# A change to a kernel

A Trainium2 kernel in raw Bass. Each change is traced through the code before it is run; then its result is given, and at the end why.

## The inputs

From the reference program:

~~~python
D_MODEL = 2048
BATCH = 1
SEQ = 256
DEPTH = 1
ATTN_HEAD_DIM = 128
ATTN_HEADS = D_MODEL // ATTN_HEAD_DIM
ATTN_WIDTH = ATTN_HEADS * ATTN_HEAD_DIM
MOBA_BLOCK = 256
MOBA_TOPK = 3
QUERY_CHUNK = 32
SSM_EXPAND = 2
SSM_INNER = SSM_EXPAND * D_MODEL
SSM_HEAD_DIM = 64
SSM_HEADS = SSM_INNER // SSM_HEAD_DIM
SSM_GROUPS = 8
SSM_STATE = 128
SSM_CONV = 4
SSM_CHUNK = 128
SSM_CONV_DIM = SSM_INNER + 2 * SSM_GROUPS * SSM_STATE
N_BRANCHES = 2
D_FF = 4 * D_MODEL
IN_SPLITS = (ATTN_WIDTH, ATTN_WIDTH, ATTN_WIDTH, SSM_INNER, SSM_CONV_DIM, SSM_HEADS, N_BRANCHES * D_MODEL)
IN_COLS = 3 * ATTN_WIDTH + SSM_INNER + SSM_CONV_DIM + SSM_HEADS + N_BRANCHES * D_MODEL
EPS = 1e-6
NEG_INF = -1e30
kernel_name = "hybrid_moba_ssd_gated_block"
_drawn_inputs = setup_inputs
def setup_inputs(seed: int = 0) -> dict:
    key = jax.random.key(seed)
    ks = jax.random.split(key, 18)
    f32 = jnp.float32
    def normal(k, shape, scale):
        return jax.random.normal(k, shape, f32) * scale
    x = normal(ks[0], (BATCH, SEQ, D_MODEL), 1.0)
    mix_norm_w = 1.0 + normal(ks[1], (DEPTH, D_MODEL), 0.02)
    w_in = normal(ks[2], (DEPTH, D_MODEL, IN_COLS), D_MODEL ** -0.5)
    q_norm_w = 1.0 + normal(ks[3], (DEPTH, ATTN_HEAD_DIM), 0.02)
    k_norm_w = 1.0 + normal(ks[4], (DEPTH, ATTN_HEAD_DIM), 0.02)
    conv_w = normal(ks[5], (DEPTH, SSM_CONV, SSM_CONV_DIM), SSM_CONV ** -0.5)
    conv_b = normal(ks[6], (DEPTH, SSM_CONV_DIM), 0.01)
    dt0 = jnp.exp(jax.random.uniform(ks[7], (DEPTH, SSM_HEADS), f32, math.log(1e-3), math.log(1e-1)))
    dt_bias = dt0 + jnp.log(-jnp.expm1(-dt0))
    a_log = jnp.log(jax.random.uniform(ks[8], (DEPTH, SSM_HEADS), f32, 1.0, 16.0))
    d_skip = 1.0 + normal(ks[9], (DEPTH, SSM_HEADS), 0.02)
    ssm_norm_w = 1.0 + normal(ks[10], (DEPTH, SSM_INNER), 0.02)
    w_attn_out = normal(ks[11], (DEPTH, ATTN_WIDTH, D_MODEL), ATTN_WIDTH ** -0.5)
    w_ssm_out = normal(ks[12], (DEPTH, SSM_INNER, D_MODEL), SSM_INNER ** -0.5)
    w_out = normal(ks[13], (DEPTH, D_MODEL, D_MODEL), D_MODEL ** -0.5)
    mlp_norm_w = 1.0 + normal(ks[14], (DEPTH, D_MODEL), 0.02)
    w_up = normal(ks[15], (DEPTH, D_MODEL, D_FF), D_MODEL ** -0.5)
    w_down = normal(ks[16], (DEPTH, D_FF, D_MODEL), D_FF ** -0.5)
    return {"x": x, "mix_norm_w": mix_norm_w, "w_in": w_in, "q_norm_w": q_norm_w, "k_norm_w": k_norm_w,
            "conv_w": conv_w, "conv_b": conv_b, "dt_bias": dt_bias, "a_log": a_log, "d_skip": d_skip,
            "ssm_norm_w": ssm_norm_w, "w_attn_out": w_attn_out, "w_ssm_out": w_ssm_out, "w_out": w_out,
            "mlp_norm_w": mlp_norm_w, "w_up": w_up, "w_down": w_down}
def setup_inputs(seed=0):
    import zlib
    import numpy as np
    out = dict(_drawn_inputs(seed))
    spreads = {}
    factors = {'mix_norm_w': 3.267,
     'q_norm_w': 8.0,
     'k_norm_w': 8.0,
     'conv_b': 7.886,
     'd_skip': 200.0,
     'ssm_norm_w': 16.128,
     'mlp_norm_w': 10.126}
    for name, (base, spread) in spreads.items():
        noise = np.random.default_rng([zlib.crc32(name.encode()), seed]).standard_normal(out[name].shape)
        drawn = base * np.exp(spread * noise) if base else spread * noise
        out[name] = __import__('jax').numpy.asarray(drawn.astype(out[name].dtype))
    for name, factor in factors.items():
        out[name] = (out[name] * factor).astype(out[name].dtype)
    return out
~~~

## The kernel

This version passes the check below. Parts that the changes do not touch are left out, as marked.

~~~python
import concourse.bass as bass
from concourse import mybir
from contextlib import ExitStack
D = 2048
T = 256
P = 128
NTOK = T // P
HD = 128
NH = D // HD
INNER = 2 * D
SHD = 64
SNH = INNER // SHD
GROUPS = 8
HG = SNH // GROUPS
GW = INNER // GROUPS
NST = 128
EPS = 1e-6
Q0, K0, V0 = 0, D, 2 * D
# ... lines 19 to 21 left out
GATE0 = DT0 + SNH
COLS = 512
KT = D // P
UK = 2
US = KT // UK
# ... lines 27 to 29 left out
B_QKV = 0
B_CONV = 12
B_SSD = 24
B_GATE = 40
B_SSM = 44
B_OUT = 52
B_MLP = 56
def build(nc, x, mix_norm_w, w_in, q_norm_w, k_norm_w, conv_w, conv_b, dt_bias, a_log, d_skip, ssm_norm_w,
# ... lines 38 to 41 left out
    u16 = mybir.dt.uint16
# ... lines 43 to 45 left out
    x, w_in, w_attn_out, w_ssm_out = x[0], w_in[0], w_attn_out[0], w_ssm_out[0]
    w_out, w_up, w_down, out = w_out[0], w_up[0], w_down[0], out[0]
    ctx = ExitStack()
    with ctx:
        BASE = 16512
        KB = 1024
        at = {"RAW": 0, "HI": 16 * KB, "LO": 32 * KB, "A": 48 * KB, "B": 80 * KB, "C": 112 * KB, "D": 144 * KB,
              "E": 164 * KB, "W": 180 * KB}
        def sb(name, region, off, shape, dt=f32):
            return nc.alloc_sbuf_tensor_at(name, shape, dt, offset=BASE + at[region] + off)
# ... lines 56 to 58 left out
        xT_hi = sb("xT_hi", "A", 0, [P, KT, T], f32r)
        xT_lo = sb("xT_lo", "A", 16 * KB, [P, KT, T], f32r)
# ... lines 61 to 64 left out
        sT_lo = sb("sT_lo", "B", 0, [P, 2 * KT, T], f32r)
        hT_hi = sb("hT_hi", "B", 0, [P, KT, T], f32r)
        hT_lo = sb("hT_lo", "B", 16 * KB, [P, KT, T], f32r)
        q_st = sb("q_st", "C", 0, [P, NTOK, COLS])
        k_st = sb("k_st", "C", 4 * KB, [P, NTOK, COLS])
        v_st = sb("v_st", "C", 8 * KB, [P, NTOK, COLS])
# ... lines 71 to 76 stand in the diff
        dist_i = sb("dist_i", "C", 24 * KB + 4608, [P, 3 * P], i32)
        xs = sb("xs", "C", 0, [P, GROUPS, NTOK, GW])
        sT_hi = sb("sT_hi", "C", 0, [P, 2 * KT, T], f32r)
# ... lines 80 to 84 left out
        BT = sb("BT", "D", 0, [P, GROUPS, T])
        CT = sb("CT", "D", 8 * KB, [P, GROUPS, T])
# ... lines 87 to 96 left out
        M = sb("M", "W", 0, [P, HG, P])
# ... lines 98 to 102 left out
        CTg = sb("CTg", "W", 19 * KB, [P, T])
        cb01 = sb("cb01", "W", 20 * KB, [P, P])
# ... lines 105 to 111 stand in the diff
        m_half = sb("m_half", "W", 4 * KB, [P, 2, NTOK, COLS], u16)
        m_tiles = sb("m_tiles", "W", 12 * KB, [P, 2, NTOK * 4, P], u16)
# ... lines 114 to 120 left out
        def small(name, shape, dt=f32):
# ... lines 122 to 124 left out
            t = sb(name, "W", woff[0], shape, dt)
# ... lines 126 to 131 left out
        NPAR = 306
        par = small("par", [P, NPAR])
        MIX_C, MLP_C, SSM_C, CB_C, QN_C, KN_C, CW_C = 0, 16, 32, 64, 112, 113, 114
# ... lines 135 to 151 left out
        eac = small("eac", [P, SNH])
        cw = small("cw", [P, 4, 4])
# ... lines 154 to 160 stand in the diff
        assert BASE + at["W"] + woff[0] <= 229344, (woff[0], 229344 - BASE - at["W"])
# ... lines 162 to 166 left out
        ps = [ctx.enter_context(nc.psum_tensor(f"ps{i}", [P, 512], f32)) for i in range(8)]
        SETS = [(ps[0], ps[1]), (ps[2], ps[3]), (ps[4], ps[5])]
        def sem(name):
            return ctx.enter_context(nc.semaphore(name))
# ... lines 171 to 177 left out
        set_free = [sem(f"set_free{k}") for k in range(3)]
# ... lines 179 to 184 left out
        const_ready = sem("const_ready")
# ... lines 186 to 210 left out
        qk_sum = sem("qk_sum")
# ... lines 212 to 219 stand in the diff
        expd = sem("expd")
# ... lines 221 to 249 left out
        y_mm = sem("y_mm")
# ... lines 251 to 254 left out
        yz_done = sem("yz_done")
        ysq_done = sem("ysq_done")
# ... lines 257 to 264 stand in the diff
        m_ready = sem("m_ready")
# ... lines 266 to 292 left out
        def fp(ap):
            return ap.bitcast(f32)
        def halves(ap):
            return ap.bitcast(u16).rearrange("p (n a) -> p a n", a=2)
# ... lines 297 to 301 left out
        def heads(ap, n):
            return ap.rearrange("p (h d) -> p h d", h=n)
        def later(n):
            return not (isinstance(n, int) and n == 0)
# ... lines 306 to 311 stand in the diff
                    sp.wait_ge(m_joined, j)
                sp.dma_start_transpose(m_tiles[:, a, :, :], m_half[:, a, :, :].rearrange("p t n -> p (t n)")) \
                    .then_inc(m_turned, 16)
            def h_turn(j, a):
                sp.wait_ge(h_halved, j + 1)
                if j:
                    sp.wait_ge(h_joined, j)
                else:
                    sp.wait_ge(m_joined, 3)
                sp.dma_start_transpose(m_tiles[:, a, :, :], h_half[:, a, :, :].rearrange("p t n -> p (t n)")) \
                    .then_inc(h_turned, 16)
            def r_turn(n, a):
                sp.wait_ge(r_halved, n + 1)
                if n:
                    sp.wait_ge(f_joined, n)
                sp.dma_start_transpose(f_half[:, a, :, :], r_half[:, a, :, :].rearrange("p t n -> p (t n)")) \
                    .then_inc(r_turned, 16)
            def c_turn(m, a):
                sp.wait_ge(c_halved, m + 1)
                if m:
                    sp.wait_ge(c_joined, m)
                sp.dma_start_transpose(c_tiles[:, a, :, :], c_half[:, a, :, :].rearrange("p t n -> p (t n)")) \
                    .then_inc(c_turned, 16)
# ... lines 335 to 341 stand in the diff
                    sp.dma_start(raw[s % SLOTS][:, :, :], src.rearrange("(k p) n -> p k n", p=P)) \
                        .then_inc(raw_in[s % SLOTS], 16)
                    if turn is not None and s >= US - 2:
                        r_turn(turn, s - US + 2)
                    if m is not None and s in (2, 3):
# ... lines 347 to 352 stand in the diff
            for kk in range(UK):
                sp.dma_start(raw[0][:, kk, :], w_in[kk * P:(kk + 1) * P, Q0:Q0 + COLS]) \
                    .then_inc((half_in, raw_in[0])[kk], 16)
            for s in range(1, SLOTS):
# ... lines 357 to 359 left out
                sp.dma_start(x_in[:, :, s * COLS:(s + 1) * COLS],
                             x[:, s * COLS:(s + 1) * COLS].rearrange("(t p) n -> p t n", p=P)) \
# ... lines 362 to 376 stand in the diff
                if later(n):
                    sp.wait_ge(seg_raw, n)
                else:
                    sp.wait_ge(arows_stored, 32)
# ... lines 381 to 383 left out
            def ssd_loads(j1):
# ... lines 385 to 391 left out
                load_block(B_SSD + 4 * j1 - 1, w_attn_out, 0, j1 * COLS - COLS)
# ... lines 393 to 403 stand in the diff
                for u in range(4):
                    load_block(B_MLP + 8 * q + u, w_up, 0, q * D + u * COLS, turn=4 * q + u - 1 if u else None)
                for d in range(4):
                    load_block(B_MLP + 8 * q + 4 + d, w_down, q * D, d * COLS, turn=4 * q + 3 if d == 0 else None)
            for d in range(3):
                sp.wait_ge(set_free[d % 2], 41 + d // 2)
# ... lines 410 to 417 left out
        def _(pe):
            mm = nc.tensor.matmul
            def transpose(dst, src):
                return nc.tensor.transpose(dst, src, ident[:, :])
# ... lines 422 to 488 left out
            def at_pv(n, hh, g):
                def f():
                    pe.wait_ge(probT_ready, n + 1)
                    if hh == 0:
                        pe.wait_ge(set_free[2], g + 1)
# ... lines 494 to 498 left out
            def attention(g):
                n0 = 4 * g
# ... lines 501 to 507 stand in the diff
                    put(6 * hh + 4, at_pv(n0 + hh, hh, g))
                return a
            def at_scores(n, hh):
                def f():
                    if later(n):
                        pe.wait_ge(aT_lo_done, n)
# ... lines 514 to 529 stand in the diff
                pe.wait_ge(xT_lo_done, 6)
                nc.tensor.transpose(ps[4][:, 0:CW_C - MLP_C], prow[0:CW_C - MLP_C, 0, :],
                                    ident[0:CW_C - MLP_C, 0:CW_C - MLP_C])
                for i in range(2):
                    last = nc.tensor.transpose(ps[4][:, 128 * (i + 1):128 * (i + 1) + 96], prow[0:96, 1 + i, :],
                                               ident[0:96, 0:96])
                last.then_inc(par_T, 1)
            def dt_matmuls():
# ... lines 538 to 542 left out
                for kt in range(1, KT):
                    last = mm(ps[6][:, 0:T], dtw_hl[:, kt, :], xT_hi[:, kt, :], start=False, stop=(kt == KT - 1))
                last.then_inc(dt_mm, 1)
            def dt_transposes():
                pe.wait_ge(dtT_ready, 1)
                for t in range(NTOK):
                    last = transpose(ps[7][:, t * P:(t + 1) * P], dtT[:, t * P:(t + 1) * P])
                last.then_inc(dt_back, 1)
            def decay_matmuls():
# ... lines 552 to 557 left out
                for c in range(NTOK):
                    last = mm(ps[6][0:SNH, T + c * P:T + (c + 1) * P], la[:, c, :], tri_mid[:, :], start=True,
                              stop=True)
                last.then_inc(dec_mm, 1)
# ... lines 562 to 564 left out
            a = {s: [x_transposes(XLEAD + s)] for s in range(1, US - XLEAD)}
            a[6] = [par_transposes]
# ... lines 567 to 580 stand in the diff
            with pe.Fori(2, 4) as g:
                qkv_group(g)
            def conv_T():
                pe.wait_ge(set_free[1], 10)
                pe.wait_ge(c_out, 7)
                for c in range(4):
                    for t in range(NTOK):
                        o = (c % 2) * T + t * P
                        last = transpose(ps[4 + c // 2][:, o:o + P], c_st[:, t, c * P:(c + 1) * P])
                last.then_inc(c_T, 1)
            def conv_back(m):
                def f():
                    pe.wait_ge(c_silu, m + 1)
                    if isinstance(m, int) and m == 4:
                        pe.wait_ge(set_free[2], 4)
                    else:
                        pe.wait_ge(c_out, m - 4)
                    for t in range(NTOK):
                        for c in range(4):
                            last = transpose(ps[4 + t][:, c * P:(c + 1) * P], cacc[:, c, t * P:(t + 1) * P])
# ... lines 601 to 609 stand in the diff
            stream(B_CONV + 4, 0, 6, xT_hi, xT_lo)
# ... lines 611 to 625 left out
            def ssd_y(n, c, g):
                def f():
# ... lines 628 to 631 left out
                    for hh in range(HG):
                        last = mm(ps[6][:, hh * SHD:(hh + 1) * SHD], M[:, hh, :], xf[:, hh, :], start=True,
# ... lines 634 to 649 left out
            def ssd_blocks(j):
# ... lines 651 to 654 left out
                stream(b + 3, 1, 11 + 2 * j, aT_hi, aT_lo, after=ssd_after(4 * j + 3, 1, 2 * j + 1))
# ... lines 656 to 676 stand in the diff
                    for t in range(NTOK):
                        o = (c % 2) * T + t * P
                        last = transpose(ps[4 + c // 2][:, o:o + P], m_st[:, t, c * P:(c + 1) * P])
                last.then_inc(m_T, 1)
            stream(B_SSM, 0, 20, sT_hi, sT_lo, ready=lambda s: pe.wait_ge(sT_lo_done, 2 * s + 2))
            stream(B_SSM + 1, 1, 20, sT_hi, sT_lo, kt0=KT, ready=lambda s: pe.wait_ge(sT_lo_done, KT + 2 * s + 2))
# ... lines 683 to 688 left out
            def h_transposes(j):
                def f():
                    pe.wait_ge(set_free[j % 2], 25 + j // 2)
                    ba = 6 if j % 2 == 0 else 4
                    if j == 3:
                        pe.wait_ge(gT_lo_done, 5)
                    for c in range(4):
                        for t in range(NTOK):
                            o = (c % 2) * T + t * P
                            last = transpose(ps[ba + c // 2][:, o:o + P],
# ... lines 699 to 733 left out
        def _(act):
# ... lines 735 to 763 left out
                def f(kks=(0, 1)):
                    act.wait_ge(x_T, i + 1)
                    for kk in kks:
                        kt = 2 * i + kk
                        A(xT_hi[:, kt, :], ps[x_bank(i, kk)][:, kk * T:(kk + 1) * T], ACT.Copy,
                          scale=par[:, MIX_C + kt:MIX_C + kt + 1]).then_inc(xT_hi_done, 1)
# ... lines 770 to 785 left out
            def par_copy():
# ... lines 787 to 789 left out
                A(par[:, CW_C + 96:NPAR], ps[4][:, 256:352], ACT.Copy).then_inc(par_ready, 1)
            def evac_qk(g, i, st):
                def f():
                    block_done(B_QKV + 3 * g + i)
# ... lines 794 to 800 stand in the diff
            def evac_v(g):
                def f():
                    block_done(B_QKV + 3 * g + 2)
                    if later(g):
                        act.wait_ge(pv, 4 * g)
# ... lines 806 to 821 stand in the diff
                    act.wait_ge(maxed, 2 * n + 2)
# ... lines 823 to 829 left out
                def f():
                    act.wait_ge(p_T, n + 1)
                    if later(n):
                        act.wait_ge(pv, n)
                    A(probT[:, :], ps[7][:, 0:3 * P], ACT.Copy).then_inc(probT_ready, 1)
                return f
            def at_hi(n):
                def f():
                    act.wait_ge(pv, n + 1)
                    A(aT_hi[:, bass.ds(n, 1), :].rearrange("p a t -> p (a t)"), ps[6][:, 0:T], ACT.Copy) \
                        .then_inc(aT_hi_done, 1)
# ... lines 841 to 843 left out
                def put(step, f):
                    a[step // 8].setdefault(step % 8, []).append(f)
# ... lines 846 to 863 left out
            def dtT_copy():
                act.wait_ge(dt_mm, 1)
                A(dtT[:, :], ps[6][:, 0:T], ACT.Copy).then_inc(dtT_ready, 1)
            def dec_chain():
# ... lines 868 to 872 left out
            def add(d, step, f):
                d.setdefault(step, []).append(f)
# ... lines 875 to 887 stand in the diff
                qkv_group(g)
            def conv_evac(m, k):
                def f():
                    block_done(B_CONV + m)
                    if later(m):
                        act.wait_ge(c_halved, m)
                    A(c_st[:, 0, :], SETS[k][0][:, :], ACT.Copy, scale=rstd1[:, 0:1])
                    A(c_st[:, 1, :], SETS[k][1][:, :], ACT.Copy, scale=rstd1[:, 1:2]).then_inc(set_free[k], 1)
                return f
            def c_halve(m, k, staged):
                def f():
                    act.wait_ge(set_free[k], staged)
                    if later(m):
                        act.wait_ge(c_turned, 32 * m)
                    A(c_half[:, :, :, :].rearrange("p a t n -> p a (t n)"),
                      halves(c_st[:, :, :].rearrange("p t n -> p (t n)")), ACT.Copy).then_inc(c_halved, 1)
# ... lines 904 to 924 left out
                def f():
                    act.wait_ge(c_tap, 12 * m + 12)
                    A(dst, cacc[:, :, :], ACT.Silu).then_inc(c_silu, 1)
                return f
            def conv_out(m):
                def f():
                    act.wait_ge(c_back, m - 3)
                    A(xs[:, bass.ds(m - 4, 1), 0, :].rearrange("p a n -> p (a n)"), ps[4][:, :], ACT.Copy)
                    A(xs[:, bass.ds(m - 4, 1), 1, :].rearrange("p a n -> p (a n)"), ps[5][:, :], ACT.Copy) \
                        .then_inc(c_out, 1)
# ... lines 935 to 956 left out
                def f():
                    act.wait_ge(seg_done, n + 1)
                    A(M[:, :, :], M[:, :, :], ACT.Exp).then_inc(dec_done, 1)
# ... lines 960 to 970 left out
                def f():
                    block_done(b)
                    for t in range(NTOK):
                        i = A(merged[:, t, bass.ds(j * COLS, COLS)], SETS[1][t][:, :], ACT.Sigmoid,
                              scale=rstd1[:, t:t + 1])
                    i.then_inc(set_free[1], 1)
# ... lines 977 to 1002 left out
            def sgate_evac(b, k, j):
                def f():
                    block_done(b)
                    for t in range(NTOK):
                        i = A(sgate[:, t, bass.ds(j * COLS, COLS)], SETS[k][t][:, :], ACT.Sigmoid,
# ... lines 1008 to 1031 stand in the diff
                return f
            def m_halve(j):
                def f():
                    act.wait_ge(m_ready, j + 1)
                    if later(j):
                        act.wait_ge(m_turned, 32 * j)
                    A(m_half[:, :, :, :].rearrange("p a t n -> p a (t n)"),
                      halves(m_st[:, :, :].rearrange("p t n -> p (t n)")), ACT.Copy).then_inc(m_halved, 1)
                return f
            def g_hi(j):
                def f():
                    act.wait_ge(m_joined, j + 1)
                    A(gT_hi[:, bass.ds(4 * j, 4), :], mT[:, :, :], ACT.Copy).then_inc(gT_hi_done, 1)
                return f
            def g_hi_last():
# ... lines 1047 to 1053 stand in the diff
                steps(B_SSM + 2 * j + 1, {2: [g_hi(j - 1)]})
            def reload_x():
                act.wait_ge(m_ready, 4)
                act.dma_start(h[:, :, :], x.rearrange("(t p) n -> p t n", p=P)).then_inc(x_again, 16)
            def h_squares(j):
                def f():
                    act.wait_ge(set_free[j % 2], 25 + j // 2)
                    act.wait_ge(h_sq, 2 * j)
                    for t in range(NTOK):
                        A(zs[:, t, :], h[:, t, j * COLS:(j + 1) * COLS], ACT.Square,
                          accum_out=hss[:, t, j:j + 1]).then_inc(h_sq, 1)
# ... lines 1065 to 1077 left out
                def f():
                    act.wait_ge(h_joined, j + 1)
                    for c in range(4):
                        kt = 4 * j + c
                        A(hT_hi[:, kt, :], mT[:, c, :], ACT.Copy,
                          scale=par[:, MLP_C + kt:MLP_C + kt + 1]).then_inc(hT_hi_done, 1)
# ... lines 1084 to 1109 left out
                def f():
                    act.wait_ge(r_ready, n + 1)
                    if later(n):
                        act.wait_ge(r_turned, 32 * n)
                    A(r_half[:, :, :, :].rearrange("p a t n -> p a (t n)"),
                      halves(r_st[:, :, :].rearrange("p t n -> p (t n)")), ACT.Copy).then_inc(r_halved, 1)
                return f
            def f_hi(n, u):
                def f():
                    act.wait_ge(f_joined, n + 1)
                    A(fT_hi[:, 4 * u:4 * u + 4, :], f_st[:, :, :], ACT.Copy).then_inc(fT_hi_done, 1)
# ... lines 1121 to 1139 left out
        def _(dve):
# ... lines 1141 to 1221 left out
            def dec_chain():
                dve.wait_ge(dec_exp, 1)
                V.tensor_tensor(dtd[:, :], dtd[:, :], dt_[:, 0, :], ALU.mult).then_inc(dt_ready, 1)
            def qk_sums(g, i):
                def f():
# ... lines 1227 to 1232 left out
                    V.tensor_scalar(ssum[:, :], ssum[:, :], 1.0 / HD, EPS, ALU.mult, ALU.add).then_inc(qk_ms, 1)
                return f
            def qk_norm(g, i, st):
                def f():
                    n = 2 * g + i
                    dve.wait_ge(qk_rstd, n + 1)
# ... lines 1239 to 1244 stand in the diff
                    if hh == 0:
# ... lines 1246 to 1248 left out
                    V.scalar_tensor_tensor(prob[:, :], dist[:, :], negslope[:, hh:hh + 1], ps[6][:, 0:3 * P],
                                           ALU.mult, ALU.add).then_inc(biased, 1)
# ... lines 1251 to 1269 left out
                def f():
                    dve.wait_ge(aT_hi_done, n + 1)
                    V.tensor_tensor(aT_lo[:, bass.ds(n, 1), :].rearrange("p a t -> p (a t)"), ps[6][:, 0:T],
                                    fp(aT_hi[:, bass.ds(n, 1), :].rearrange("p a t -> p (a t)")),
                                    ALU.subtract).then_inc(aT_lo_done, 1)
                return f
            def attention(n0, g):
                a = [{} for _ in range(3)]
                slope_group[0] = g
                def put(step, f):
                    a[step // 8].setdefault(step % 8, []).append(f)
# ... lines 1281 to 1285 left out
            def add(d, step, f):
                d.setdefault(step, []).append(f)
# ... lines 1288 to 1300 stand in the diff
            with dve.Fori(2, 4) as g:
# ... lines 1302 to 1363 left out
                def f():
                    dve.wait_ge(cbm_done, n + 1)
                    dve.wait_ge(dec_done, n + 1)
                    V.tensor_tensor(M[:, :, :], M[:, :, :], over(cbm[:, :], 1, HG), ALU.mult) \
                        .then_inc(M_ready, 1)
# ... lines 1369 to 1392 left out
                def f():
                    dve.wait_ge(y_done, g + 1)
                    dve.wait_ge(set_free[0], 11 + g)
                    v = xs[:, bass.ds(g, 1), :, :].rearrange("p a t n -> p (a t) n")
                    V.tensor_tensor(v, v, zs[:, :, :], ALU.mult).then_inc(yz_done, 1)
# ... lines 1398 to 1434 left out
                              6: [y_gated(g + 1, 1)], 7: [y_norm(g + 1), merge_attn(b + 3, j)]})
# ... lines 1436 to 1455 stand in the diff
                    dve.wait_ge(set_free[0], 21 + j)
                    if later(j):
                        dve.wait_ge(m_halved, j)
                    for t in range(NTOK):
                        V.tensor_tensor(m_st[:, t, :], SETS[1][t][:, :], s_half[:, t, :], ALU.add) \
                            .then_inc((m_step, set_free[1])[t], 1)
                    for t in range(NTOK):
                        dve.wait_ge((m_step, set_free[1])[t], (3 * j + 1, 21 + j)[t])
# ... lines 1464 to 1476 left out
            def g_lo(j):
                def f():
                    dve.wait_ge(gT_hi_done, j + 1)
                    V.tensor_tensor(gT_lo[:, bass.ds(4 * j, 4), :], mT[:, :, :], fp(gT_hi[:, bass.ds(4 * j, 4), :]),
                                    ALU.subtract).then_inc(gT_lo_done, 1)
                return f
            def g_lo_last():
                for i in range(2):
# ... lines 1485 to 1491 stand in the diff
                steps(B_SSM + 2 * j + 1, {0: [m_join(j - 1)], 3: [g_lo(j - 1)], 7: [merge_ssm(j)]})
# ... lines 1493 to 1541 left out
                def f():
                    dve.wait_ge(set_free[1], 28 + 4 * q)
                    V.tensor_tensor(r_st[:, :, :], r_st[:, :, :], r_st[:, :, :], ALU.mult).then_inc(r_ready, 1)
# ... lines 1545 to 1556 left out
                def f():
                    dve.wait_ge(fT_hi_done, n + 1)
                    V.tensor_tensor(fT_lo[:, 4 * u:4 * u + 4, :], f_st[:, :, :], fp(fT_hi[:, 4 * u:4 * u + 4, :]),
                                    ALU.subtract).then_inc(fT_lo_done, 1)
# ... lines 1561 to 1597 left out
        def _(pool):
# ... lines 1599 to 1705 left out
            pool.wait_ge(c_out, 8)
# ... lines 1707 to 1724 stand in the diff
                    .then_inc(m_ready, 1)
            pool.wait_ge(hms_done, 1)
            G.tensor_tensor(rstd2[:, :], hs2[:, :], neghalf[:, 0:2], ALU.pow).then_inc(rstd2_ready, 1)
            with pool.Fori(0, 4) as q:
                for u in range(3):
                    pool.wait_ge(set_free[u % 2], 27 + 4 * q + u // 2)
                    G.tensor_tensor(r_st[:, :, :], r_st[:, :, :], r_st[:, :, :], ALU.mult).then_inc(r_ready, 1)
# ... lines 1732 to 1747 left out
~~~

## The check

Each version is built for the chip and then run in the instruction-level simulator with its race detector on. The run must end, and the outputs must be finite and agree with the reference within bounds. A version can fail by a data race, a semaphore race, a deadlock, NaN or inf, wrong values, a read of memory that it has not written, or a refusal by the build. The simulator fills memory that was never written with NaN and refuses most reads of bytes that still belong to an earlier tile. The race detector takes semaphore waits and drains, with what follows from them, as order. Queue order serves between TensorE's matmuls and transposes, except in the row-tile case below; on another engine it does not order a compute instruction's write after an earlier compute instruction's read, whatever the distance. It also counts as data races, when nothing orders them, two engines on one PSUM bank and 32-partition quadrant, reads included; two matmuls from different row tiles of one tiling mode into one bank and quadrant; and two Pool instructions in which different Q7 cores both read or both write the same 16 partitions, the cores being counted from each operand's start partition. A wait on an engine's compute instruction covers its earlier compute instructions. Most reads of SBUF or PSUM bytes last written under another tensor's name are refused, padding included.

## Change 1, to the kernel above

~~~diff
--- before.py
+++ after.py
@@ -71,6 +71,9 @@
         sq = sb("sq", "C", 12 * KB, [P, 8, HD])
         qT = sb("qT", "C", 16 * KB, [P, 4, T])
         kT = sb("kT", "C", 20 * KB, [P, 4, T])
+        q_half = sb("q_half", "E", 0, [P, 2, NTOK, COLS], u16)
+        q_tiles = sb("q_tiles", "E", 4 * KB, [P, 2, NTOK * 4, P], u16)
+        q_turn_st = sb("q_turn_st", "E", 8 * KB, [P, 4, T])
         prob = sb("prob", "C", 24 * KB, [P, 3 * P])
         probT = sb("probT", "C", 24 * KB + 1536, [P, 3 * P])
         dist = sb("dist", "C", 24 * KB + 3072, [P, 3 * P])
@@ -105,7 +108,9 @@
         cbm = sb("cbm", "W", 20 * KB + 512, [P, P])
         dtT = sb("dtT", "W", 0, [P, T])
         la = sb("la", "W", 1 * KB, [P, NTOK, SNH])
-        y_st = [sb(f"y_st{i}", "W", 4 * KB * i, [P, NTOK, GW]) for i in range(2)]
+        y_half = [sb(f"y_half{i}", "W", 4 * KB * i, [P, 2, NTOK, GW], u16) for i in range(2)]
+        y_tiles = [sb(f"y_tiles{i}", "W", 8 * KB + 4 * KB * i, [P, 2, NTOK * 4, P], u16) for i in range(2)]
+        yT = sb("yT", "W", 16 * KB, [P, 4, T])
         blank = sb("blank", "W", 4 * KB, [P, P])
         s_half = sb("s_half", "W", 0, [P, NTOK, COLS])
         m_st = sb("m_st", "W", 8 * KB, [P, NTOK, COLS])
@@ -154,7 +159,6 @@
         cb = small("cb", [P, 4])
         gss = small("gss", [P, 2])
         grs = small("grs", [P, 2])
-        sw = [small(f"sw{i}", [P, 4]) for i in range(2)]
         hss = small("hss", [P, NTOK, 4])
         hs2 = small("hs2", [P, 2])
         rstd2 = small("rstd2", [P, 2])
@@ -212,8 +216,12 @@
         qk_ms = sem("qk_ms")
         qk_rstd = sem("qk_rstd")
         qk_normed = sem("qk_normed")
-        qk_T = sem("qk_T")
-        qkT_ready = sem("qkT_ready")
+        q_halved = sem("q_halved")
+        q_turned = sem("q_turned")
+        q_joined = sem("q_joined")
+        qT_ready = sem("qT_ready")
+        k_T = sem("k_T")
+        kT_ready = sem("kT_ready")
         scores = sem("scores")
         biased = sem("biased")
         maxed = sem("maxed")
@@ -257,8 +265,9 @@
         yms_done = sem("yms_done")
         yrs_done = sem("yrs_done")
         yfin = sem("yfin")
-        y_copied = sem("y_copied")
-        y_T = sem("y_T")
+        y_halved = sem("y_halved")
+        y_turned = [sem(f"y_turned{i}") for i in range(2)]
+        y_joined = sem("y_joined")
         sT_hi_done = sem("sT_hi_done")
         sT_lo_done = sem("sT_lo_done")
         m_step = sem("m_step")
@@ -306,6 +315,12 @@
         block = ctx.enter_context(nc.Block())
         @block.sync
         def _(sp):
+            def q_turn(g, a):
+                sp.wait_ge(q_halved, g + 1)
+                if g:
+                    sp.wait_ge(q_joined, g)
+                sp.dma_start_transpose(q_tiles[:, a, :, :], q_half[:, a, :, :].rearrange("p t n -> p (t n)")) \
+                    .then_inc(q_turned, 16)
             def m_turn(j, a):
                 sp.wait_ge(m_halved, j + 1)
                 if j:
@@ -335,7 +350,20 @@
             def conv_turns(j, s):
                 if s in (0, 1) and 2 <= j <= 12:
                     c_turn(j - 2, s)
-            def load_block(b, w, row0, col0, turn=None, conv=None, m=None, h=None):
+            def y_turn(G, a):
+                sp.wait_ge(y_halved, G + 1)
+                if G > 1:
+                    sp.wait_ge(y_joined, G - 1)
+                else:
+                    sp.wait_ge(ysq_done, 16)
+                sp.dma_start_transpose(y_tiles[G % 2][:, a, :, :], y_half[G % 2][:, a, :, :].rearrange("p t n -> p (t n)")) \
+                    .then_inc(y_turned[G % 2], 16)
+            def gate_turns(jb, s):
+                if jb and s in (0, 1):
+                    y_turn(2 * jb - 2, s)
+                if jb and s in (4, 5):
+                    y_turn(2 * jb - 1, s - 4)
+            def load_block(b, w, row0, col0, gate=None, turn=None, conv=None, q=None, m=None, h=None):
                 for s in range(SLOTS if isinstance(b, int) and b == 0 else 0, US):
                     sp.wait_ge(lo_ready, US * b + s - SLOTS + 1)
                     src = w[bass.ds(row0 + s * UK * P, UK * P), bass.ds(col0, COLS)]
@@ -347,6 +375,10 @@
                         m_turn(m, s - 2)
                     if h is not None and s in (2, 3):
                         h_turn(h, s - 2)
+                    if q is not None and s >= US - 2:
+                        q_turn(q, s - US + 2)
+                    if gate is not None:
+                        gate_turns(gate, s)
                     if conv is not None:
                         conv_turns(conv, s)
             sp.dma_start(prow[0:KT, 3, :], mix_norm_w[0].rearrange("(a b) -> a b", b=P)).then_inc(mix_loaded, 16)
@@ -362,15 +394,15 @@
                     .then_inc(x_loaded[s + 1], 16)
             load_block(B_QKV, w_in, 0, Q0)
             load_block(B_QKV + 1, w_in, 0, K0)
-            load_block(B_QKV + 2, w_in, 0, V0)
+            load_block(B_QKV + 2, w_in, 0, V0, q=0)
             sp.wait_ge(dec_exp, 1)
             for c in range(NTOK):
                 sp.dma_start(arows[c, :, :, :].rearrange("g h l -> (g h) l"), acumT[0:SNH, c * P:(c + 1) * P]) \
                     .then_inc(arows_stored, 16)
-            with sp.Fori(1, 4) as g:
+            for g in range(1, 4):
                 load_block(B_QKV + 3 * g, w_in, 0, Q0 + g * COLS)
                 load_block(B_QKV + 3 * g + 1, w_in, 0, K0 + g * COLS)
-                load_block(B_QKV + 3 * g + 2, w_in, 0, V0 + g * COLS)
+                load_block(B_QKV + 3 * g + 2, w_in, 0, V0 + g * COLS, q=g)
             for m in range(12):
                 load_block(B_CONV + m, w_in, 0, XBC0 + (INNER + m * COLS if m < 4 else (m - 4) * COLS), conv=m)
             def load_rows(n, g, c):
@@ -393,11 +425,13 @@
             ssd_loads(1)
             with sp.Fori(2, 5) as j1:
                 ssd_loads(j1)
-            with sp.Fori(0, 4) as j:
-                load_block(B_GATE + j, w_in, 0, GATE0 + D + j * COLS)
             for j in range(4):
+                load_block(B_GATE + j, w_in, 0, GATE0 + D + j * COLS, gate=j)
+            load_block(B_SSM, w_ssm_out, 0, 0, gate=4)
+            load_block(B_SSM + 1, w_ssm_out, D, 0)
+            for j in range(1, 4):
                 load_block(B_SSM + 2 * j, w_ssm_out, 0, j * COLS)
-                load_block(B_SSM + 2 * j + 1, w_ssm_out, D, j * COLS, m=j - 1 if j else None)
+                load_block(B_SSM + 2 * j + 1, w_ssm_out, D, j * COLS, m=j - 1)
             for j in range(4):
                 load_block(B_OUT + j, w_out, 0, j * COLS, h=j - 2 if j >= 2 else None)
             for q in range(4):
@@ -501,7 +535,8 @@
                 a = [{} for _ in range(3)]
                 def put(step, f):
                     a[step // 8].setdefault(step % 8, []).append(f)
-                put(0, lambda: pe.wait_ge(qkT_ready, 2 * g + 2))
+                put(0, lambda: pe.wait_ge(kT_ready, g + 1))
+                put(0, lambda: pe.wait_ge(qT_ready, g + 1))
                 for hh in range(4):
                     put(6 * hh, at_scores(n0 + hh, hh))
                     put(6 * hh + 2, at_transpose(n0 + hh))
@@ -514,16 +549,15 @@
                     mm(ps[6][:, 0:T], qT[:, hh, P:T], kT[:, hh, :], start=True, stop=True)
                     mm(ps[6][:, T:T + P], qT[:, hh, 0:P], kT[:, hh, 0:P], start=True, stop=True).then_inc(scores, 1)
                 return f
-            def qk_transposes(g):
-                def f():
-                    for i, (st, (ba, bb)) in enumerate(((q_st, SETS[0]), (k_st, SETS[1]))):
-                        pe.wait_ge(qk_normed, 2 * g + i + 1)
-                        pe.wait_ge(set_free[i], g + 1)
-                        for hh in range(4):
-                            for t in range(NTOK):
-                                o = (hh % 2) * T + t * P
-                                last = transpose((ba, bb)[hh // 2][:, o:o + P], st[:, t, hh * HD:(hh + 1) * HD])
-                        last.then_inc(qk_T, 1)
+            def k_transposes(g):
+                def f():
+                    pe.wait_ge(qk_normed, 2 * g + 2)
+                    pe.wait_ge(set_free[1], g + 1)
+                    for hh in range(4):
+                        for t in range(NTOK):
+                            o = (hh % 2) * T + t * P
+                            last = transpose(SETS[1][hh // 2][:, o:o + P], k_st[:, t, hh * HD:(hh + 1) * HD])
+                    last.then_inc(k_T, 1)
                 return f
             def par_transposes():
                 pe.wait_ge(par_loaded, 16 * 7)
@@ -567,14 +601,13 @@
             stream(B_QKV, 0, 0, xT_hi, xT_lo, ready=lambda s: pe.wait_ge(xT_lo_done, 2 * s + 2), after=a, from_unit=1)
             stream(B_QKV + 1, 1, 0, xT_hi, xT_lo, after={0: [dt_matmuls], 1: [dt_transposes]})
             pe.wait_ge(par_ready, 1)
-            stream(B_QKV + 2, 2, 0, xT_hi, xT_lo, after={1: [decay_matmuls], 4: [qk_transposes(0)]})
+            stream(B_QKV + 2, 2, 0, xT_hi, xT_lo, after={1: [decay_matmuls], 4: [k_transposes(0)]})
             pe.wait_ge(dec_exp, 1)
             def qkv_group(g):
                 a = attention(g - 1)
-                a[2].setdefault(4, []).insert(0, qk_transposes(g))
-                pe.wait_ge(qkT_ready, 2 * g - 1)
+                a[2].setdefault(4, []).insert(0, k_transposes(g))
                 stream(B_QKV + 3 * g, 0, g, xT_hi, xT_lo, after=a[0])
-                pe.wait_ge(qkT_ready, 2 * g)
+                pe.wait_ge(kT_ready, g)
                 stream(B_QKV + 3 * g + 1, 1, g, xT_hi, xT_lo, after=a[1])
                 stream(B_QKV + 3 * g + 2, 2, g, xT_hi, xT_lo, after=a[2])
             qkv_group(1)
@@ -601,9 +634,8 @@
                     last.then_inc(c_back, 1)
                 return f
             a = attention(3)
-            pe.wait_ge(qkT_ready, 7)
             stream(B_CONV, 0, 4, xT_hi, xT_lo, after=a[0])
-            pe.wait_ge(qkT_ready, 8)
+            pe.wait_ge(kT_ready, 4)
             stream(B_CONV + 1, 1, 4, xT_hi, xT_lo, after=a[1])
             stream(B_CONV + 2, 0, 5, xT_hi, xT_lo, after=a[2])
             stream(B_CONV + 3, 1, 5, xT_hi, xT_lo)
@@ -656,21 +688,9 @@
             ssd_blocks(0)
             with pe.Fori(1, 4) as j:
                 ssd_blocks(j)
-            def y_transposes(G, i):
-                def f():
-                    pe.wait_ge(y_copied, G + 1)
-                    for c in range(4):
-                        for t in range(NTOK):
-                            o = (c % 2) * T + t * P
-                            last = transpose(ps[4 + 2 * i + c // 2][:, o:o + P], y_st[i][:, t, c * P:(c + 1) * P])
-                    last.then_inc(y_T, 1)
-                return f
             with pe.Fori(0, 2) as i:
                 for k in range(2):
-                    jb = 2 * i + k
-                    G = 2 * jb
-                    stream(B_GATE + jb, k, 18 + i, xT_hi, xT_lo,
-                           after={2: [y_transposes(G, 0)], 6: [y_transposes(G + 1, 1)]})
+                    stream(B_GATE + 2 * i + k, k, 18 + i, xT_hi, xT_lo)
             def m_transposes():
                 pe.wait_ge(m_ready, 4)
                 for c in range(4):
@@ -794,7 +814,7 @@
                     if isinstance(g, int) and g == 0:
                         act.wait_ge(rstd1_ready, 1)
                     else:
-                        act.wait_ge(qk_T, 2 * g - 1 + i)
+                        act.wait_ge((q_halved, k_T)[i], g)
                     A(st[:, 0, :], SETS[i][0][:, :], ACT.Copy, scale=rstd1[:, 0:1])
                     A(st[:, 1, :], SETS[i][1][:, :], ACT.Copy, scale=rstd1[:, 1:2]).then_inc(set_free[i], 1)
                 return f
@@ -806,16 +826,30 @@
                     A(v_st[:, 0, :], SETS[2][0][:, :], ACT.Copy, scale=rstd1[:, 0:1])
                     A(v_st[:, 1, :], SETS[2][1][:, :], ACT.Copy, scale=rstd1[:, 1:2]).then_inc(set_free[2], 1)
                 return f
-            def evac_qkT(g):
-                def f():
-                    for i, (dst, w) in enumerate(((qT, QN_C), (kT, KN_C))):
-                        act.wait_ge(qk_T, 2 * g + i + 1)
-                        act.wait_ge(const_ready, 2)
-                        if later(g):
-                            act.wait_ge(scores, 4 * g)
-                        A(dst[:, 0:2, :], heads(SETS[i][0][:, :], 2), ACT.Copy, scale=par[:, w:w + 1])
-                        A(dst[:, 2:4, :], heads(SETS[i][1][:, :], 2), ACT.Copy, scale=par[:, w:w + 1]) \
-                            .then_inc(qkT_ready, 1)
+            def q_halve(g):
+                def f():
+                    act.wait_ge(qk_normed, 2 * g + 1)
+                    if later(g):
+                        act.wait_ge(q_turned, 32 * g)
+                    A(q_half[:, :, :, :].rearrange("p a t n -> p a (t n)"),
+                      halves(q_st[:, :, :].rearrange("p t n -> p (t n)")), ACT.Copy).then_inc(q_halved, 1)
+                return f
+            def copy_qT(g):
+                def f():
+                    act.wait_ge(q_joined, g + 1)
+                    act.wait_ge(const_ready, 2)
+                    if later(g):
+                        act.wait_ge(scores, 4 * g)
+                    A(qT[:, :, :], q_turn_st[:, :, :], ACT.Copy, scale=par[:, QN_C:QN_C + 1]).then_inc(qT_ready, 1)
+                return f
+            def evac_kT(g):
+                def f():
+                    act.wait_ge(k_T, g + 1)
+                    if later(g):
+                        act.wait_ge(scores, 4 * g)
+                    A(kT[:, 0:2, :], heads(SETS[1][0][:, :], 2), ACT.Copy, scale=par[:, KN_C:KN_C + 1])
+                    A(kT[:, 2:4, :], heads(SETS[1][1][:, :], 2), ACT.Copy, scale=par[:, KN_C:KN_C + 1]) \
+                        .then_inc(kT_ready, 1)
                 return f
             def at_exp(n):
                 def f():
@@ -875,13 +909,15 @@
                 return d
             w = {5: [dtw_round], 6: [x_squares], 7: [par_copy, evac_qk(0, 0, q_st)]}
             steps(B_QKV, w, early={s: [x_hi(XLEAD + s)] for s in range(US - XLEAD)})
-            steps(B_QKV + 1, {1: [dtT_copy], 2: [dt_chain], 7: [evac_qk(0, 1, k_st)]})
-            steps(B_QKV + 2, {1: [dec_chain], 4: [evac_qkT(0)], 7: [evac_v(0)]})
+            steps(B_QKV + 1, {1: [dtT_copy], 2: [dt_chain], 6: [q_halve(0)], 7: [evac_qk(0, 1, k_st)]})
+            steps(B_QKV + 2, {1: [dec_chain], 4: [evac_kT(0)], 5: [copy_qT(0)], 7: [evac_v(0)]})
             def qkv_group(g):
                 a = attention(4 * g - 4)
                 steps(B_QKV + 3 * g, add(a[0], 7, evac_qk(g, 0, q_st)))
+                add(a[1], 5, q_halve(g))
                 steps(B_QKV + 3 * g + 1, add(a[1], 7, evac_qk(g, 1, k_st)))
-                a[2].setdefault(4, []).insert(0, evac_qkT(g))
+                a[2].setdefault(4, []).insert(0, evac_kT(g))
+                add(a[2], 5, copy_qT(g))
                 steps(B_QKV + 3 * g + 2, add(a[2], 7, evac_v(g)))
             qkv_group(1)
             with act.Fori(2, 4) as g:
@@ -1008,24 +1044,37 @@
                               scale=rstd1[:, t:t + 1])
                     i.then_inc(set_free[k], 1)
                 return f
-            def s_hi(G, i):
-                def f():
-                    act.wait_ge(y_T, G + 1)
+            def y_halve(G):
+                def f():
+                    act.wait_ge(yfin, 2 * G + 2)
+                    if G > 1:
+                        act.wait_ge(y_turned[G % 2], 32 * (G // 2))
+                    else:
+                        act.wait_ge(y_mm, 16)
+                        act.wait_ge(yz_done, 8)
+                    A(y_half[G % 2][:, :, :, :].rearrange("p a t n -> p a (t n)"),
+                      halves(xs[:, G, :, :].rearrange("p t n -> p (t n)")), ACT.Copy).then_inc(y_halved, 1)
+                return f
+            def s_hi(G):
+                def f():
+                    act.wait_ge(y_joined, G + 1)
                     for c in range(4):
-                        A(sT_hi[:, bass.ds(4 * G + c, 1), :].rearrange("p a t -> p (a t)"),
-                          ps[4 + 2 * i + c // 2][:, (c % 2) * T:(c % 2 + 1) * T], ACT.Copy,
-                          scale=sw[i][:, c:c + 1]).then_inc(sT_hi_done, 1)
-                return f
-            with act.Fori(0, 2) as i:
-                for k in range(2):
-                    jb = 2 * i + k
-                    steps(B_GATE + jb, {2: [s_hi(2 * jb, 0)], 6: [s_hi(2 * jb + 1, 1)],
-                                        7: [sgate_evac(B_GATE + jb, k, jb)]})
+                        kt = 4 * G + c
+                        A(sT_hi[:, kt, :], yT[:, c, :], ACT.Copy,
+                          scale=par[:, SSM_C + kt:SSM_C + kt + 1]).then_inc(sT_hi_done, 1)
+                return f
+            for jb in range(4):
+                steps(B_GATE + jb, {0: [y_halve(2 * jb)], 2: [s_hi(2 * jb - 1)] if jb else [],
+                                    4: [y_halve(2 * jb + 1)], 6: [s_hi(2 * jb)],
+                                    7: [sgate_evac(B_GATE + jb, jb % 2, jb)]})
             def half_evac(j):
                 def f():
                     block_done(B_SSM + 2 * j)
                     if later(j):
                         act.wait_ge(m_step, 3 * j)
+                    else:
+                        act.wait_ge(y_turned[0], 32 * 4)
+                        act.wait_ge(y_turned[1], 32 * 4)
                     for t in range(NTOK):
                         i = A(s_half[:, t, :], SETS[0][t][:, :], ACT.Copy)
                     i.then_inc(set_free[0], 1)
@@ -1047,7 +1096,7 @@
                 act.wait_ge(m_T, 1)
                 for i in range(2):
                     A(gT_hi[:, 12 + 2 * i:14 + 2 * i, :], heads(ps[4 + i][:, :], 2), ACT.Copy).then_inc(gT_hi_done, 1)
-            steps(B_SSM, {7: [half_evac(0)]})
+            steps(B_SSM, {2: [s_hi(7)], 7: [half_evac(0)]})
             steps(B_SSM + 1)
             with act.Fori(1, 4) as j:
                 steps(B_SSM + 2 * j, {2: [m_halve(j - 1)], 7: [half_evac(j)]})
@@ -1239,6 +1288,16 @@
                     v = st[:, :, :].rearrange("p t (h d) -> p (t h) d", d=HD)
                     V.tensor_tensor(v, v, over(rqk[:, :], 2, HD), ALU.mult).then_inc(qk_normed, 1)
                 return f
+            def q_join(g):
+                def f():
+                    dve.wait_ge(q_turned, 32 * g + 32)
+                    if later(g):
+                        dve.wait_ge(qT_ready, g)
+                    for a in range(2):
+                        i = V.tensor_copy(halves(q_turn_st[:, :, :].rearrange("p c t -> p (c t)"))[:, a, :],
+                                          q_tiles[:, a, :, :].rearrange("p (t c) l -> p c t l", t=NTOK))
+                    i.then_inc(q_joined, 1)
+                return f
             def at_bias(n, hh):
                 def f():
                     dve.wait_ge(scores, n + 1)
@@ -1288,13 +1347,14 @@
                 return d
             steps(B_QKV, {5: [dtw_rest], 6: [x_mean]}, early={s: [x_lo(XLEAD + s)] for s in range(US - XLEAD)})
             steps(B_QKV + 1, {2: [dt_chain], 4: [qk_sums(0, 0)], 5: [qk_norm(0, 0, q_st)]})
-            steps(B_QKV + 2, {1: [qk_sums(0, 1)], 2: [dec_chain], 3: [qk_norm(0, 1, k_st)]})
+            steps(B_QKV + 2, {1: [qk_sums(0, 1)], 2: [dec_chain], 3: [qk_norm(0, 1, k_st), q_join(0)]})
             def qkv_group(g):
                 a = attention(4 * g - 4, g - 1)
                 add(a[1], 1, qk_sums(g, 0))
                 add(a[1], 3, qk_norm(g, 0, q_st))
                 add(a[2], 1, qk_sums(g, 1))
                 add(a[2], 3, qk_norm(g, 1, k_st))
+                add(a[2], 4, q_join(g))
                 for i in range(3):
                     steps(B_QKV + 3 * g + i, a[i])
             qkv_group(1)
@@ -1436,20 +1496,27 @@
             ssd_blocks(0)
             with dve.Fori(1, 4) as j:
                 ssd_blocks(j)
-            def s_lo(G, i):
-                def f():
-                    for half in range(2):
-                        dve.wait_ge(sT_hi_done, 4 * G + 2 * half + 2)
-                        for cc in range(2):
-                            c = 2 * half + cc
-                            V.scalar_tensor_tensor(
-                                sT_lo[:, bass.ds(4 * G + c, 1), :].rearrange("p a t -> p (a t)"),
-                                ps[4 + 2 * i + half][:, cc * T:(cc + 1) * T], sw[i][:, c:c + 1],
-                                fp(sT_hi[:, bass.ds(4 * G + c, 1), :].rearrange("p a t -> p (a t)")),
-                                ALU.mult, ALU.subtract).then_inc(sT_lo_done, 1)
-                return f
-            with dve.Fori(0, 4) as jb:
-                steps(B_GATE + jb, {2: [s_lo(2 * jb, 0)], 6: [s_lo(2 * jb + 1, 1)]})
+            def y_join(G):
+                def f():
+                    dve.wait_ge(y_turned[G % 2], 32 * (G // 2) + 32)
+                    if G:
+                        dve.wait_ge(sT_lo_done, 4 * G)
+                    for a in range(2):
+                        i = V.tensor_copy(halves(yT[:, :, :].rearrange("p c t -> p (c t)"))[:, a, :],
+                                          y_tiles[G % 2][:, a, :, :].rearrange("p (t c) l -> p c t l", t=NTOK))
+                    i.then_inc(y_joined, 1)
+                return f
+            def s_lo(G):
+                def f():
+                    for c in range(4):
+                        kt = 4 * G + c
+                        dve.wait_ge(sT_hi_done, kt + 1)
+                        V.scalar_tensor_tensor(sT_lo[:, kt, :], yT[:, c, :], par[:, SSM_C + kt:SSM_C + kt + 1],
+                                               fp(sT_hi[:, kt, :]), ALU.mult, ALU.subtract).then_inc(sT_lo_done, 1)
+                return f
+            for jb in range(4):
+                steps(B_GATE + jb, {1: [y_join(2 * jb - 1)] if jb else [], 3: [s_lo(2 * jb - 1)] if jb else [],
+                                    5: [y_join(2 * jb)], 7: [s_lo(2 * jb)]})
             def merge_ssm(j):
                 def f():
                     block_done(B_SSM + 2 * j + 1)
@@ -1485,7 +1552,7 @@
                     dve.wait_ge(gT_hi_done, 4 + i)
                     V.tensor_tensor(gT_lo[:, 12 + 2 * i:14 + 2 * i, :], heads(ps[4 + i][:, :], 2),
                                     fp(gT_hi[:, 12 + 2 * i:14 + 2 * i, :]), ALU.subtract).then_inc(gT_lo_done, 1)
-            steps(B_SSM)
+            steps(B_SSM, {1: [y_join(7)], 3: [s_lo(7)]})
             steps(B_SSM + 1, {7: [merge_ssm(0)]})
             with dve.Fori(1, 4) as j:
                 steps(B_SSM + 2 * j)
@@ -1707,18 +1774,6 @@
             with pool.Fori(1, 4) as j:
                 ssd_groups(j)
             y_rstd(7)
-            def y_copy(Gn, i):
-                pool.wait_ge(yfin, 2 * Gn + 2)
-                G.tensor_copy(y_st[i][:, :, :], xs[:, bass.ds(Gn, 1), :, :].rearrange("p a t n -> p (a t) n"))
-                G.tensor_copy(sw[i][:, :], par[:, bass.ds(SSM_C + 4 * Gn, 4)]).then_inc(y_copied, 1)
-            pool.wait_ge(y_mm, 16)
-            pool.wait_ge(yz_done, 8)
-            y_copy(0, 0)
-            y_copy(1, 1)
-            with pool.Fori(1, 4) as j:
-                for i in range(2):
-                    pool.wait_ge(sT_lo_done, 8 * j - 4 + 4 * i)
-                    y_copy(2 * j + i, i)
             with pool.Fori(0, 4) as j:
                 pool.wait_ge(m_step, 3 * j + 3)
                 G.tensor_tensor(m_st[:, :, :], m_st[:, :, :], merged[:, :, bass.ds(j * COLS, COLS)], ALU.add) \
~~~

### Trace

1. Hunks in order.
 - Layout: `q_half` E 0–4 KB, `q_tiles` E 4–8 KB, `q_turn_st` E 8–12 KB. `y_st` becomes `y_half` (W 0–8 KB), `y_tiles` (W 8–16 KB) and `yT` (W 16–20 KB). `sw` goes.
 - Semaphores: `q_halved`, `q_turned`, `q_joined`, `qT_ready`, `k_T`, `kT_ready`; `y_halved`, `y_turned[2]`, `y_joined`.
 - SP: `q_turn`, `y_turn`, `gate_turns`; QKV and gate loops unrolled.
 - PE: q and y transposes removed, `k_transposes` stays in SETS[1], waits renamed.
 - ACT: `q_halve`, `copy_qT`, `evac_kT`, `y_halve`, new `s_hi`, two waits in `half_evac(0)`.
 - DVE: `q_join`, `y_join`, new `s_lo`.
 - Pool: `y_copy` removed.

2. Space. The E additions end at 12 KB of 16 KB (164 to 180 KB). `yT` ends at 20 KB in W, where `cb01` starts. The small-tensor area shrinks by `sw`. No total grows near the limit.

3. Do step functions run before or after the unit's own rounding? In the kept DVE code `steps(B_SSM + 1, {7: [merge_ssm(0)]})` calls `block_done(B_SSM + 1)`, which needs unit 7 multiplied. So functions run after `lo` of their unit.

4. Does `q_join(0)` at step 3 of block 2 deadlock? `q_turn(0, 1)` follows the load s=7, whose wait is `lo_ready` ≥ 8·2+7−4+1 = 20, that is units 0..3 of block 2. DVE has finished `lo` of unit 3 before its step-3 functions, so the load proceeds. `q_turn` needs `q_halved` 1, from ACT block 1 step 6, itself needing `qk_normed` 1 from DVE block 1 step 5. ACT takes `copy_qT(0)` at step 5. For g=1..3 the join is at step 4, one unit looser. No cycle.

5. q buffer reuse, g=2. ACT overwrites `q_st` after `q_halved` 2, its own earlier read's completion. `q_half` waits `q_turned` 64; `q_tiles` waits `q_joined` 2; `q_turn_st` waits `qT_ready` 2; `qT` waits `scores` 8. Each reader is followed by a wait on that reader. Both DMAs of one g share `q_turned`, and only the full 32g+32 is waited on. The next pair starts after `q_joined`, so no increments mix. The Trainium skill's DMA page asks for full counts, and that is met.

6. Removed PE waits. Set 0 no longer receives transposes, so `qkT_ready` 2g−1 and 7 protect nothing. Set 1 keeps `kT_ready` g before block 3g+1 and 4 before `B_CONV + 1`. `attention` waits both `kT_ready` and `qT_ready` g+1. PE has `set_free[1]` g+1 before writing `k_T`. These close.

7. Does `evac_kT(0)` lack something, having dropped `const_ready` 2? It reads `par[:, KN_C]`, copied by ACT's `par_copy`. PE waits `par_ready` 1 before block 2, and ACT waits `k_T` from that block, so that copy is ordered. If a second writer of KN_C signals `const_ready`, this would be a race; the incrementing lines are left out. `copy_qT` retains the wait for QN_C. Nothing printed shows KN_C written again.

8. E aliases. Other tenants of E are left out. The first write there, `q_halve(0)`, follows `dt_mm` and `qk_normed` 1, so earlier PE and DVE work is ordered. By the end `copy_qT(3)` has waited `q_joined` 4, covering the DMA reads and DVE reads of `q_half` and `q_tiles`.

9. Gate-phase progress, relative units.
 - G=0: `y_halve(0)` at ACT block 0 step 0. `y_turn(0, 0)` follows load (1,0), needing `lo` of (0,4); `y_turn(0, 1)` follows load (1,1), needing (0,5). `y_join(0)` is at DVE (0,5), after that `lo`. `s_hi(0)` is at ACT step 6 and `s_lo(0)` at DVE step 7.
 - G=1: `y_halve(1)` at (0,4); turns after loads (1,4), (1,5), needing `lo` (1,0), (1,1); the join at (1,1) is legal; `s_hi(1)` (1,2), `s_lo(1)` (1,3).
 - G=2: `y_halve(2)` at (1,0) waits `y_turned[0]` 32; the turn waits `y_joined` 1; the join is at (1,5).
 - G=7: turns at B_SSM loads 4 and 5, join at B_SSM step 1, `s_lo(7)` at step 3. This gives `sT_lo_done` 32, as PE's last `KT + 2·7 + 2` needs.

10. Is `yT` overwritten early? `y_join(G)` waits `sT_lo_done` 4G. That covers DVE's reads, and DVE's earlier `sT_hi_done` waits cover ACT's reads. `y_turned[i]` for G and G+2 is separated by `y_joined` G+1; parity semaphores keep G=0 and G=1 apart.

11. `sT_hi` shares region C with `xs`: group G of each is 4 KB at 4G KB. ACT reads `xs` G in `y_halve(G)` and writes `sT_hi` there in `s_hi(G)`. Queue order would not serve, but `y_halved` → SP → `y_turned` → DVE → `y_joined` → ACT does. `xs` G is final by `yfin` 2G+2. `sT_lo` in B is first written at DVE gate step 7, after DVE's own `merge_attn(b + 3, j)`, placed on the block that streams `aT`; its wait is not printed. The Fori indices became Python integers, so `xs[:, G, :, :]` and `kt` are plain slices.

12. W aliases. `y_half` replaces `y_st` at the same bytes with the same `y_mm` 16 and `yz_done` 8. `y_tiles` adds `ysq_done` 16 on SP, behind `y_halved`, which carries `y_mm`. `yT` overlies `CTg` at 19 KB, and the `y_mm` chain reaches DVE through SP. Some tenants of 8–19 KB are left out.
 - Afterwards: `s_half` over `y_half[0]` waits both `y_turned` at 128 (4 groups × 32).
 - `m_st` over `y_tiles[0]`: DVE read it in `y_join(6)`, then waited `sT_hi_done`, set by ACT after `y_joined` 7.
 - `m_half` and `m_tiles` follow ACT's wait on `y_joined` 8.

13. Operands and values. All transposes are u16, 128 partitions, SBUF destination, on SP alone, so no second transposing stream is shown. The half-word copy by ACT is exact, since 16-bit integers fit fp32. Tile index t·4+c read as `p c t l` matches `yT` [c, t·128+l]. `y_join` writes a 2-D view from a 4-D one with equal counts of 1024; the existing join's body is left out. The weight columns SSM_C+kt match the old `sw` columns.

14. Removed Pool `y_copy` leaves no waiter on `y_copied` or `y_T`. Pool continues with `m_step`. ps[4] to ps[7] are next used by PE under `m_ready` 4 or `set_free`, later than the SSD readers.

15. No printed fault remains. The riskiest new access is `s_hi` overwriting `xs` through `sT_hi`, closed by `act.wait_ge(y_joined, G + 1)`; the tightest schedule is `y_join(0)` at step 5, closed by `lo` preceding the step functions. The residual doubts are the dropped `const_ready` wait and the hidden tenants of E and W. The forecast is that it passes.

Verdict before the run: it passes the check (chance of passing: 77 in 100).

### Result

The version passed the check. It also gave the right result on a Trainium2 chip.

## Why change 1 passed

A near version failed with a semaphore race:

~~~text
SemaphoreRace: SP (I-1070) increments semaphore 203:y_turned from 32 to 48 and is not ordered after DVE (I-13723)'s wait for it >= 32, which can be met by SP (I-1056) (incremented it to 16), SP (I-1061) (incremented it to 32) and also by SP (I-1061) (incremented it to 32) and this update: on hardware the wait may pass after either.
~~~

From that version to this one:

~~~diff
--- before.py
+++ after.py
@@ -267,5 +267,5 @@
         yfin = sem("yfin")
         y_halved = sem("y_halved")
-        y_turned = sem("y_turned")
+        y_turned = [sem(f"y_turned{i}") for i in range(2)]
         y_joined = sem("y_joined")
         sT_hi_done = sem("sT_hi_done")
@@ -358,5 +358,5 @@
                     sp.wait_ge(ysq_done, 16)
                 sp.dma_start_transpose(y_tiles[G % 2][:, a, :, :], y_half[G % 2][:, a, :, :].rearrange("p t n -> p (t n)")) \
-                    .then_inc(y_turned, 16)
+                    .then_inc(y_turned[G % 2], 16)
             def gate_turns(jb, s):
                 if jb and s in (0, 1):
@@ -1049,5 +1049,5 @@
                     act.wait_ge(yfin, 2 * G + 2)
                     if G > 1:
-                        act.wait_ge(y_turned, 32 * G - 32)
+                        act.wait_ge(y_turned[G % 2], 32 * (G // 2))
                     else:
                         act.wait_ge(y_mm, 16)
@@ -1074,5 +1074,6 @@
                         act.wait_ge(m_step, 3 * j)
                     else:
-                        act.wait_ge(y_turned, 32 * 8)
+                        act.wait_ge(y_turned[0], 32 * 4)
+                        act.wait_ge(y_turned[1], 32 * 4)
                     for t in range(NTOK):
                         i = A(s_half[:, t, :], SETS[0][t][:, :], ACT.Copy)
@@ -1498,5 +1499,5 @@
             def y_join(G):
                 def f():
-                    dve.wait_ge(y_turned, 32 * G + 32)
+                    dve.wait_ge(y_turned[G % 2], 32 * (G // 2) + 32)
                     if G:
                         dve.wait_ge(sT_lo_done, 4 * G)
~~~

The easiest break is two `y` turns in flight together. SP lets `y_turn(1, a)` go without any join: for G = 1 it waits only `y_halved` 2 and `ysq_done` 16, because `y_joined` is awaited only `if G > 1`. Nothing in `y_turn` holds its transposes until DVE has passed `y_join(0)`'s wait. The loads before them also wait `lo_ready`, whose increments are left out; the message reports no order from those waits.

In the near version both groups raised one `y_turned`. The message shows SP I-1070 raising it from 32 to 48, unordered with DVE I-13723's wait for 32. SP issues the turns in the order of G, so I-1056 and I-1061 are the two transposes of G = 0 and the third increment is the first transpose of G = 1. The wait is that of `y_join(0)`, the only DVE wait there with `32 * G + 32` equal to 32. The message adds that on hardware the wait may pass after either update.

Here `.then_inc(y_turned[G % 2], 16)` gives G = 1 its own semaphore, and DVE waits `y_turned[G % 2]` for `32 * (G // 2) + 32`. The next pair on a semaphore belongs to G + 2, and SP issues it after `y_joined` G + 1, which follows `y_join(G)`.

The deciding rule, that an increment which a wait did not count must be ordered after that wait or after the increments it counted, bears on the message and the check. The Trainium skill's DMA page agrees: one semaphore per in-flight slot, since a later DMA's early engine completions can fill the count.

The trace in hindsight. Step 10 decided it: "parity semaphores keep G=0 and G=1 apart", with G and G + 2 separated by `y_joined` G + 1. Recounted, `y_turn(2, a)` waits `y_joined` 1 and `half_evac(0)` waits 4 × 32 = 128 on each semaphore. Step 15 ranked the overwrite of `xs` as riskiest; the near run points to the semaphore instead.

Steps 7, 8, 11 and 12 rested partly on left-out lines: the `const_ready` increments, the tenants of E and W, and the wait in `merge_attn`. The simulator pass settles those doubts for the checker, and the no-cycle claims of steps 4 and 9. The right result on the chip does not by itself exclude a rare race there.

To carry over. When double-buffered DMA turns may overlap, check for each wait whether the next buffer's increment is ordered after that wait or after the increments it counts; if it is ordered after neither, give each buffer its own semaphore, and check that its reuse waits for the consumer.
